# A change to a kernel

A Trainium2 kernel in Tile. Each change is traced through the code before it is run; then its result is given, and at the end why.

## The reference

~~~python
import math
import jax, jax.numpy as jnp
from jax import lax
import numpy as np
D_MODEL = 2048
BATCH = 1
SEQ = 256
DEPTH = 2
N_MIXERS = 2
N_HEADS = 8
HEAD_DIM_QK = 128
HEAD_DIM_V = 256
Q_BLOCK = 128
D_RNN = D_MODEL
N_RNN_BLOCKS = 8
RNN_BLOCK = D_RNN // N_RNN_BLOCKS
CONV_WIDTH = 4
RG_C = 8.0
D_FF = 4 * D_MODEL
D_PLE = 256
N_ATTN = (DEPTH + 1) // 2
N_REC = DEPTH // 2
EPS = 1e-6
kernel_name = 'hybrid_diffattn_rglru_sqrelu_ple'
def rmsnorm(x, g):
    xf = x.astype(jnp.float32)
    y = xf * lax.rsqrt(jnp.mean(xf * xf, axis=-1, keepdims=True) + EPS)
    return (y * g.astype(jnp.float32)).astype(x.dtype)
def lambda_init(layer_idx):
    return 0.8 - 0.6 * math.exp(-0.3 * layer_idx)
def diff_attention(xn, w_qkv, g_q, g_k, lam_q1, lam_k1, lam_q2, lam_k2, g_sub, w_o, lam0):
    B, S, _ = xn.shape
    nq = N_HEADS * 2 * HEAD_DIM_QK
    qkv = xn @ w_qkv
    q, k, v = jnp.split(qkv, [nq, 2 * nq], axis=-1)
    q = rmsnorm(q.reshape(B, S, N_HEADS, 2, HEAD_DIM_QK), g_q)
    k = rmsnorm(k.reshape(B, S, N_HEADS, 2, HEAD_DIM_QK), g_k)
    v = v.reshape(B, S, N_HEADS, HEAD_DIM_V)
    lam = (jnp.exp(jnp.sum(lam_q1.astype(jnp.float32) * lam_k1.astype(jnp.float32)))
           - jnp.exp(jnp.sum(lam_q2.astype(jnp.float32) * lam_k2.astype(jnp.float32)))
           + lam0)
    slopes = jnp.exp2(-8.0 * jnp.arange(1, N_HEADS + 1, dtype=jnp.float32) / N_HEADS)
    scale = HEAD_DIM_QK ** -0.5
    n_blk = S // Q_BLOCK
    qb = q.reshape(B, n_blk, Q_BLOCK, N_HEADS, 2, HEAD_DIM_QK).transpose(1, 0, 2, 3, 4, 5)
    k_pos = jnp.arange(S)
    def block(args):
        q_blk, start = args
        s = jnp.einsum('bqhcd,bkhcd->bhcqk', q_blk, k,
                       preferred_element_type=jnp.float32) * scale
        q_pos = start + jnp.arange(Q_BLOCK)
        dist = (q_pos[:, None] - k_pos[None, :]).astype(jnp.float32)
        s = s - slopes[None, :, None, None, None] * dist
        s = jnp.where(dist >= 0, s, -jnp.inf)
        pr = jax.nn.softmax(s, axis=-1)
        attn = pr[:, :, 0] - lam * pr[:, :, 1]
        return jnp.einsum('bhqk,bkhd->bqhd', attn, v,
                          preferred_element_type=jnp.float32)
    o = lax.map(block, (qb, jnp.arange(n_blk) * Q_BLOCK))
    o = o.transpose(1, 0, 2, 3, 4).reshape(B, S, N_HEADS, HEAD_DIM_V)
    o = rmsnorm(o, g_sub) * (1.0 - lam0)
    return o.reshape(B, S, N_HEADS * HEAD_DIM_V).astype(xn.dtype) @ w_o
def rglru_block(xn, w_in, conv_w, conv_b, w_ga, b_ga, w_gx, b_gx, lam, w_o):
    B, S, _ = xn.shape
    u = xn @ w_in
    gate, xr = jnp.split(u, 2, axis=-1)
    y = jax.nn.gelu(gate, approximate=True)
    xc = lax.conv_general_dilated(
        xr, conv_w[:, None, :].astype(xr.dtype), window_strides=(1,),
        padding=[(CONV_WIDTH - 1, 0)], dimension_numbers=('NWC', 'WIO', 'NWC'),
        feature_group_count=D_RNN) + conv_b
    xb = xc.reshape(B, S, N_RNN_BLOCKS, RNN_BLOCK)
    r = jax.nn.sigmoid((jnp.einsum('bsni,nij->bsnj', xb, w_ga).reshape(B, S, D_RNN)
                        + b_ga).astype(jnp.float32))
    ig = jax.nn.sigmoid((jnp.einsum('bsni,nij->bsnj', xb, w_gx).reshape(B, S, D_RNN)
                         + b_gx).astype(jnp.float32))
    log_a = -RG_C * r * jax.nn.softplus(-lam.astype(jnp.float32))
    a = jnp.exp(log_a)
    b = jnp.sqrt(-jnp.expm1(2.0 * log_a)) * (ig * xc.astype(jnp.float32))
    def combine(left, right):
        a1, b1 = left
        a2, b2 = right
        return a1 * a2, a2 * b1 + b2
    _, h = lax.associative_scan(combine, (a, b), axis=1)
    return (h.astype(xn.dtype) * y) @ w_o
def sqrelu_mlp(xn, w_up, w_down):
    return jnp.square(jax.nn.relu(xn @ w_up)) @ w_down
def setup_inputs(seed: int = 0) -> dict:
    key = jax.random.key(seed)
    ks = jax.random.split(key, 32)
    f32 = jnp.float32
    D, H, DK, DV = D_MODEL, N_HEADS, HEAD_DIM_QK, HEAD_DIM_V
    def nrm(k, shape, scale):
        return jax.random.normal(k, shape, f32) * scale
    def gain(k, shape):
        return 1.0 + 0.05 * jax.random.normal(k, shape, f32)
    a_c = jax.random.uniform(ks[20], (N_REC, D_RNN), f32, 0.9, 0.999)
    s = a_c ** (1.0 / RG_C)
    lam_rec = jnp.log(s) - jnp.log1p(-s)
    return {
        'x': jax.random.normal(ks[0], (BATCH, SEQ, D), f32),
        'p': jax.random.normal(ks[1], (DEPTH, BATCH, SEQ, D_PLE), f32),
        'g_mix': gain(ks[2], (DEPTH, D)),
        'g_mlp': gain(ks[3], (DEPTH, D)),
        'g_ple': gain(ks[4], (DEPTH, D)),
        'w_qkv': nrm(ks[5], (N_ATTN, D, 4 * H * DK + H * DV), D ** -0.5),
        'g_q': gain(ks[6], (N_ATTN, DK)),
        'g_k': gain(ks[7], (N_ATTN, DK)),
        'lam_q1': nrm(ks[8], (N_ATTN, DK), 0.1),
        'lam_k1': nrm(ks[9], (N_ATTN, DK), 0.1),
        'lam_q2': nrm(ks[10], (N_ATTN, DK), 0.1),
        'lam_k2': nrm(ks[11], (N_ATTN, DK), 0.1),
        'g_sub': gain(ks[12], (N_ATTN, DV)),
        'w_o_attn': nrm(ks[13], (N_ATTN, H * DV, D), (H * DV) ** -0.5),
        'w_in_rec': nrm(ks[14], (N_REC, D, 2 * D_RNN), D ** -0.5),
        'conv_w': nrm(ks[15], (N_REC, CONV_WIDTH, D_RNN), CONV_WIDTH ** -0.5),
        'conv_b': nrm(ks[16], (N_REC, D_RNN), 0.01),
        'w_gate_a': nrm(ks[17], (N_REC, N_RNN_BLOCKS, RNN_BLOCK, RNN_BLOCK), RNN_BLOCK ** -0.5),
        'b_gate_a': nrm(ks[18], (N_REC, D_RNN), 0.01),
        'w_gate_x': nrm(ks[19], (N_REC, N_RNN_BLOCKS, RNN_BLOCK, RNN_BLOCK), RNN_BLOCK ** -0.5),
        'b_gate_x': nrm(ks[21], (N_REC, D_RNN), 0.01),
        'lam_rec': lam_rec,
        'w_o_rec': nrm(ks[22], (N_REC, D_RNN, D), D_RNN ** -0.5),
        'w_up': nrm(ks[23], (DEPTH, D, D_FF), D ** -0.5),
        'w_down': nrm(ks[24], (DEPTH, D_FF, D), D_FF ** -0.5),
        'w_ple_proj': nrm(ks[25], (DEPTH, D_PLE, D), D_PLE ** -0.5),
        'w_ple_gate': nrm(ks[26], (DEPTH, D, D), D ** -0.5),
    }
def reference(x, p, g_mix, g_mlp, g_ple, w_qkv, g_q, g_k, lam_q1, lam_k1, lam_q2,
              lam_k2, g_sub, w_o_attn, w_in_rec, conv_w, conv_b, w_gate_a, b_gate_a,
              w_gate_x, b_gate_x, lam_rec, w_o_rec, w_up, w_down, w_ple_proj,
              w_ple_gate):
    h = x
    for i in range(DEPTH):
        xn = rmsnorm(h, g_mix[i])
        j = i // N_MIXERS
        if i % N_MIXERS == 0:
            mix = diff_attention(xn, w_qkv[j], g_q[j], g_k[j], lam_q1[j], lam_k1[j],
                                 lam_q2[j], lam_k2[j], g_sub[j], w_o_attn[j],
                                 lambda_init(i))
        else:
            mix = rglru_block(xn, w_in_rec[j], conv_w[j], conv_b[j], w_gate_a[j],
                              b_gate_a[j], w_gate_x[j], b_gate_x[j], lam_rec[j],
                              w_o_rec[j])
        h = h + mix
        h = h + sqrelu_mlp(rmsnorm(h, g_mlp[i]), w_up[i], w_down[i])
        ple_gate = jax.nn.sigmoid(rmsnorm(h, g_ple[i]) @ w_ple_gate[i])
        h = h + ple_gate * (p[i] @ w_ple_proj[i])
    return h
_drawn_inputs = setup_inputs
def setup_inputs(seed=0):
    import zlib
    import numpy as np
    out = dict(_drawn_inputs(seed))
    spreads = {}
    factors = {'g_ple': 7.817, 'conv_b': 4.552, 'b_gate_a': 64.0, 'b_gate_x': 30.094}
    for name, (base, spread) in spreads.items():
        noise = np.random.default_rng([zlib.crc32(name.encode()), seed]).standard_normal(out[name].shape)
        drawn = base * np.exp(spread * noise) if base else spread * noise
        out[name] = __import__('jax').numpy.asarray(drawn.astype(out[name].dtype))
    for name, factor in factors.items():
        out[name] = (out[name] * factor).astype(out[name].dtype)
    return out
~~~

## The kernel

This version passes the check below.

~~~python
import math
from contextlib import ExitStack
import concourse.bass as bass
import concourse.tile as tile
from concourse import mybir
from concourse.masks import make_identity
from concourse._compat import with_exitstack
F32 = mybir.dt.float32
F32R = mybir.dt.float32r
AF = mybir.ActivationFunctionType
ALU = mybir.AluOpType
AX = mybir.AxisListType
ENG = mybir.EngineType
PSUM = bass.MemoryType.PSUM
P = 128
D = 2048
SEQ = 256
NT = SEQ // P
NH = 8
DK = 128
DV = 256
DFF = 4 * D
DPLE = 256
NB = 512
EPS = 1e-6
KT_D = D // P
KC = 4
SK = 2
W_RAW = 3
W_SPLIT = 4
GW_AT = 3
GELU_C = math.sqrt(2.0 / math.pi)
NEG = -3.0e38
def lambda_init(i):
    return 0.8 - 0.6 * math.exp(-0.3 * i)
class Chunk:
    def __init__(self, src, nk):
        self.nk, self.raw, self.pre = nk, None, None
        self.pieces = [(lambda raw: raw[:, :nk], src)]
class Sub:
    own = None
    def __init__(self, chunk, k0):
        self.chunk, self.k0, self.hi, self.lo = chunk, k0, None, None
class Group:
    def __init__(self, w, k0, nk, n0, lhs, evict, flip=False):
        self.lhs, self.evict, self.nk, self.flip, self.subs, self.pre = lhs, evict, nk, flip, [], {}
        for c in range(0, nk, KC):
            n = min(KC, nk - c)
            r0 = (k0 + c) * P
            src = w[r0 : r0 + n * P, n0 : n0 + NB].rearrange("(c p) n -> p c n", p=P)
            ch = Chunk(src, n)
            self.subs += [Sub(ch, s) for s in range(0, n, SK)]
@with_exitstack
def trunk_kernel(ctx: ExitStack, tc, a, out):
    nc = tc.nc
    cp = ctx.enter_context(tc.tile_pool(name="cp", bufs=1))
    wraw = ctx.enter_context(tc.tile_pool(name="wraw", bufs=W_RAW))
    wsp = ctx.enter_context(tc.tile_pool(name="wsp", bufs=W_SPLIT))
    xp = ctx.enter_context(tc.tile_pool(name="xp", bufs=2))
    wk = ctx.enter_context(tc.tile_pool(name="wk", bufs=2))
    def t4(shape, dtype=F32):
        return wk.tile(shape, dtype, tag="t4", name="t4", bufs=3)
    def v4(shape, dtype=F32):
        return wk.tile(shape, dtype, tag="v4", name="v4", bufs=2)
    def t2(shape, dtype=F32):
        return wk.tile(shape, dtype, tag="t2", name="t2", bufs=3)
    def t1(shape, dtype=F32):
        return wk.tile(shape, dtype, tag="t1", name="t1", bufs=3)
    def big(shape, dtype=F32):
        return wk.tile(shape, dtype, tag="big", name="big", bufs=4)
    sm = ctx.enter_context(tc.tile_pool(name="sm", bufs=4))
    ps_acc = ctx.enter_context(tc.tile_pool(name="ps_acc", bufs=6, space=PSUM))
    ps_tp = ctx.enter_context(tc.tile_pool(name="ps_tp", bufs=2, space=PSUM))
    def psum(shape):
        return ps_acc.tile(shape, F32, tag="acc", name="acc")
    x = a["x"][0]
    p = a["p"]
    o_v = out[0].rearrange("(t p) d -> p t d", p=P)
    state = {"tick": 0}
    pending = []
    def defer(delay, fn):
        pending.append((state["tick"] + delay, len(pending), fn))
    def run_due(everything=False):
        while True:
            due = [e for e in pending if everything or e[0] <= state["tick"]]
            if not due:
                return
            for e in due:
                pending.remove(e)
                e[2]()
    h = cp.tile([P, NT, D], F32, name="h")
    x_v = x.rearrange("(t p) d -> p t d", p=P)
    def load_x(c0, n):
        nc.sync.dma_start(h[:, :, c0 : c0 + n], x_v[:, :, c0 : c0 + n])
    ident = cp.tile([P, P], F32, name="ident")
    make_identity(nc, ident)
    mhalf = cp.tile([P, 8], F32, name="mhalf")
    nc.gpsimd.memset(mhalf, -0.5)
    rows_g = t1([P, P])
    rows_a = t1([P, P])
    rows_b = t1([P, P])
    def vec_rows(v):
        return v.rearrange("l (c q) -> (l c) q", q=P)
    def load_rows(rows, names, queue=nc.gpsimd):
        at = 0
        for nm in names:
            v = vec_rows(a[nm]) if nm != "conv_w" else vec_rows(a[nm][0])
            queue.dma_start(rows[at : at + v.shape[0]], v)
            at += v.shape[0]
        return at
    def columns(rows, cols):
        n = cols.shape[1]
        tp = ps_tp.tile([P, NB], F32, name="tp")
        nc.tensor.transpose(tp[:, :n], rows[:n], ident[:n, :n])
        nc.vector.tensor_copy(cols, tp[:, :n])
    G_MIX, G_MLP, G_PLE = 0, 32, 64
    ng, na, nv = 32, 68, 128
    cols_g = cp.tile([P, ng], F32, name="cols_g")
    cols_a = cp.tile([P, na], F32, name="cols_a")
    cols_b = cp.tile([P, nv], F32, name="cols_b")
    load_rows(rows_g, ("g_mix",), nc.scalar)
    warm = sm.tile([P, 8], F32, name="warm", bufs=1)
    def gain(i):
        return cols_g[:, i : i + 1] if i < ng else cols_a[:, i - ng : i - ng + 1]
    g_sub = cols_a[:, 66:68]
    conv_w = cols_b[:, 0:64]
    conv_b = cols_b[:, 64:80]
    b_ga = cols_b[:, 80:96]
    b_gx = cols_b[:, 96:112]
    lam_r = cols_b[:, 112:128]
    LAM0 = lambda_init(0)
    gqs = cp.tile([P, 1], F32, name="gqs")
    gks = cols_a[:, 65:66]
    gss = cp.tile([P, 2], F32, name="gss")
    neg_lam = cp.tile([P, 1], F32, name="neg_lam")
    mtab = cp.tile([P, NT, SEQ], F32, name="mtab")
    def const_loads():
        load_rows(rows_a, ("g_mlp", "g_ple", "g_q", "g_k", "g_sub"))
        load_rows(rows_b, ("conv_w", "conv_b", "b_gate_a", "b_gate_x", "lam_rec"))
    def const_columns():
        columns(rows_a, cols_a)
        columns(rows_b, cols_b)
        nc.vector.tensor_scalar_mul(gqs, cols_a[:, 64:65], DK**-0.5)
        nc.vector.tensor_scalar_mul(gss, g_sub, 1.0 - LAM0)
    def lam_setup():
        lamv = t2([P, 4, DK])
        for i, nm in enumerate(("lam_q1", "lam_k1", "lam_q2", "lam_k2")):
            nc.gpsimd.dma_start(lamv[:, i], a[nm][0].partition_broadcast(P))
        def finish():
            lamm = t1([P, 2, DK])
            nc.vector.tensor_tensor(lamm, lamv[:, 0::2], lamv[:, 1::2], op=ALU.mult)
            lams = sm.tile([P, 2], F32, name="lams", bufs=1)
            nc.vector.tensor_reduce(lams, lamm, axis=AX.X, op=ALU.add)
            lame = sm.tile([P, 2], F32, name="lame", bufs=1)
            nc.scalar.activation(lame, lams, AF.Exp)
            nc.vector.tensor_tensor(neg_lam, lame[:, 1:2], lame[:, 0:1], op=ALU.subtract)
            nc.vector.tensor_scalar(neg_lam, neg_lam, LAM0, None, op0=ALU.subtract)
        defer(4, finish)
    def mask_setup():
        nc.gpsimd.iota(
            mtab, pattern=[[-P, NT], [1, SEQ]], base=0, channel_multiplier=-1, allow_small_or_imprecise_dtypes=True
        )
        nc.gpsimd.affine_select(
            mtab, mtab, pattern=[[P, NT], [-1, SEQ]], compare_op=ALU.is_ge, fill=NEG, base=0, channel_multiplier=1
        )
    sp8 = cp.tile([P, 16], F32, name="sp8")
    nsp8 = cp.tile([P, 16], F32, name="nsp8")
    def softplus_setup():
        def t(nm):
            return sm.tile([P, 16], F32, name=nm, bufs=1)
        neg, ab, u, s, s2, acc, ser = (t("sf" + c) for c in "nausqce")
        nc.vector.tensor_scalar_mul(neg, lam_r, -1.0)
        nc.vector.tensor_tensor(ab, lam_r, neg, op=ALU.max)
        nc.scalar.activation(u, ab, AF.Exp, scale=-1.0)
        nc.vector.tensor_scalar_add(s, u, 2.0)
        nc.vector.reciprocal(s, s)
        nc.vector.tensor_tensor(s, s, u, op=ALU.mult)
        nc.vector.tensor_tensor(s2, s, s, op=ALU.mult)
        nc.vector.tensor_scalar(acc, s2, 1.0 / 19, 1.0 / 17, op0=ALU.mult, op1=ALU.add)
        for d in (15, 13, 11, 9, 7, 5, 3, 1):
            nc.vector.tensor_tensor(acc, acc, s2, op=ALU.mult)
            nc.vector.tensor_scalar_add(acc, acc, 1.0 / d)
        nc.vector.scalar_tensor_tensor(ser, in0=acc, scalar=2.0, in1=s, op0=ALU.mult, op1=ALU.mult)
        nc.vector.scalar_tensor_tensor(ser, in0=neg, scalar=0.0, in1=ser, op0=ALU.max, op1=ALU.add)
        nc.vector.tensor_scalar_mul(sp8, ser, 8.0)
        nc.vector.tensor_scalar_mul(nsp8, ser, -8.0)
    def mm3(ps, lh, ll, rh, rl, start, stop):
        nc.tensor.matmul(ps, lhsT=lh, rhs=rh, start=start, stop=False)
        nc.tensor.matmul(ps, lhsT=lh, rhs=rl, start=False, stop=False)
        nc.tensor.matmul(ps, lhsT=ll, rhs=rh, start=False, stop=stop)
    def split(hi, lo, src):
        nc.scalar.copy(hi, src)
        nc.vector.tensor_tensor(lo, src, hi.bitcast(F32), op=ALU.subtract)
    def split_scaled(hi, lo, src, scale):
        nc.scalar.activation(hi, src, AF.Copy, scale=scale)
        nc.vector.scalar_tensor_tensor(lo, in0=src, scalar=scale, in1=hi.bitcast(F32), op0=ALU.mult, op1=ALU.subtract)
    def rstd(ss, n, width, name):
        m = sm.tile([P, n], F32, name=name + "_m")
        nc.gpsimd.tensor_scalar(m, ss, 1.0 / width, EPS, op0=ALU.mult, op1=ALU.add)
        r = sm.tile([P, n], F32, name=name + "_r")
        nc.gpsimd.tensor_tensor(r, m, mhalf[:, :n], op=ALU.pow)
        return r
    def x32(shape):
        return xp.tile(shape, F32R, tag="x32", name="x32")
    class Operand:
        def __init__(self, hi, lo):
            self.hi, self.lo = hi, lo
        def lhs(self, kt, t):
            return self.hi[:, kt, t * P : (t + 1) * P], self.lo[:, kt, t * P : (t + 1) * P]
    class Wide(Operand):
        def __init__(self):
            self.both = x32([P, KT_D, 2, SEQ])
            self.hi, self.lo = self.both[:, :, 0], self.both[:, :, 1]
    class Norm(Wide):
        def __init__(self, gcol):
            super().__init__()
            self.g = gcol
            self.ss = sm.tile([P, NT, D // NB], F32, name="n_ss", bufs=2)
            self.r = self.r2 = None
        def stat(self, nb):
            for t in range(NT):
                junk = t2([P, NB])
                nc.scalar.activation(
                    junk, h[:, t, nb * NB : (nb + 1) * NB], AF.Square, accum_out=self.ss[:, t, nb : nb + 1]
                )
            if nb == D // NB - 1:
                tot = sm.tile([P, NT], F32, name="n_tot", bufs=2)
                nc.vector.tensor_reduce(tot, self.ss, axis=AX.X, op=ALU.add)
                self.r = rstd(tot, NT, D, "n")
                self.r2 = sm.tile([P, NT], F32, name="n_r2", bufs=2)
                nc.gpsimd.tensor_tensor(self.r2, self.r, self.r, op=ALU.mult)
        def transpose(self, nb, b):
            tp = ps_tp.tile([P, 2, SEQ], F32, name="tp")
            k0 = nb * 4 + b * 2
            for i in range(2):
                for t in range(NT):
                    nc.tensor.transpose(
                        tp[:, i, t * P : (t + 1) * P], h[:, t, (k0 + i) * P : (k0 + i + 1) * P], ident
                    )
            for i in range(2):
                split_scaled(self.hi[:, k0 + i], self.lo[:, k0 + i], tp[:, i], gain(self.g + k0 + i))
        def rt(self, t):
            return self.r[:, t : t + 1]
        def feed(self, nb):
            self.stat(nb)
            for b in range(2):
                defer(1 + b, lambda b=b: self.transpose(nb, b))
    def stream(groups):
        subs = [s for g in groups for s in g.subs]
        chunks = []
        for s in subs:
            if not chunks or chunks[-1] is not s.chunk:
                chunks.append(s.chunk)
        cidx = {id(c): i for i, c in enumerate(chunks)}
        done = {"load": 0, "split": 0}
        def load_to(i):
            while done["load"] < min(i + 1, len(chunks)):
                c = chunks[done["load"]]
                c.raw = wraw.tile([P, KC, NB], F32, name="w_raw")
                if c.pre is not None:
                    c.pre()
                for dst, src in c.pieces:
                    if callable(src):
                        src()
                    else:
                        nc.sync.dma_start(dst(c.raw), src)
                done["load"] += 1
        def split_to(i):
            while done["split"] < min(i + 1, len(subs)):
                s = subs[done["split"]]
                load_to(cidx[id(s.chunk)])
                if s.own is not None:
                    s.own(s)
                else:
                    s.hi = wsp.tile([P, SK, NB], F32R, name="w_hi")
                    s.lo = wsp.tile([P, SK, NB], F32R, name="w_lo")
                    split(s.hi, s.lo, s.chunk.raw[:, s.k0 : s.k0 + SK])
                done["split"] += 1
        j = 0
        for g in groups:
            acc = [psum([P, NB]) for _ in range(4 if g.flip else NT)]
            kt = 0
            for i, s in enumerate(g.subs):
                load_to(cidx[id(s.chunk)] + W_RAW - 1)
                if i in g.pre:
                    g.pre[i](split_to)
                split_to(j + W_SPLIT - 1)
                j += 1
                if s.own is not None:
                    continue
                if g.flip:
                    x = g.lhs()
                    for f in range(4):
                        fs = slice(f * P, (f + 1) * P)
                        for kk in range(SK):
                            k = kt + kk
                            parts = [
                                (acc[f][:, :SEQ], s.lo[:, kk, fs], x.hi[:, k]),
                                (acc[f], s.hi[:, kk, fs], x.both[:, k].rearrange("p a t -> p (a t)")),
                            ]
                            if k == 0:
                                parts.reverse()
                            for n, (o, lh, rh) in enumerate(parts):
                                nc.tensor.matmul(
                                    o, lhsT=lh, rhs=rh, start=k == 0 and n == 0, stop=k == g.nk - 1 and n == 1
                                )
                else:
                    for t in range(NT):
                        for kk in range(SK):
                            k = kt + kk
                            lh, ll = g.lhs(k, t)
                            mm3(acc[t], lh, ll, s.hi[:, kk], s.lo[:, kk], k == 0, k == g.nk - 1)
                kt += SK
                state["tick"] += 1
                run_due()
            g.evict(acc)
        run_due(everything=True)
    groups = []
    pT = {}
    def p_setup(l):
        p_sb = t2([P, NT, DPLE])
        nc.gpsimd.dma_start(p_sb, p[l, 0].rearrange("(t q) d -> q t d", q=P))
        pT[l] = Operand(*(wk.tile([P, 2, SEQ], F32R, name="pT" + c, bufs=1) for c in "hl"))
        def transpose():
            tp = ps_tp.tile([P, 2, SEQ], F32, name="tp")
            for k in range(2):
                for t in range(NT):
                    nc.tensor.transpose(tp[:, k, t * P : (t + 1) * P], p_sb[:, t, k * P : (k + 1) * P], ident)
            split(pT[l].hi, pT[l].lo, tp)
        defer(4, transpose)
    n0 = Norm(G_MIX)
    attnT = [[big([P, 4, 3, P], F32R) for _ in range(2)] for _ in range(2)]
    qk = {}
    def qk_evict(which, hp):
        def evict(acc):
            qn = t4([P, NT, NB])
            for t in range(NT):
                nc.scalar.activation(qn[:, t], acc[t], AF.Copy, scale=n0.rt(t))
            ss = sm.tile([P, NT * 4], F32, name="q_ss")
            for t in range(NT):
                sq = t2([P, 4, DK])
                nc.scalar.activation(sq, acc[t], AF.Square, scale=n0.rt(t))
                nc.vector.tensor_reduce(ss[:, t * 4 : t * 4 + 4], sq, axis=AX.X, op=ALU.add)
            r = rstd(ss, NT * 4, DK, "q")
            def normalize():
                q8 = qn.rearrange("p t (g d) -> p (t g) d", d=DK)
                nc.vector.tensor_tensor(q8, q8, r.unsqueeze(2).broadcast_to([P, NT * 4, DK]), op=ALU.mult)
            defer(1, normalize)
            w = 0 if which == "q" else 2
            def transpose(b):
                if "t" not in qk:
                    qk["t"] = x32([P, 2, 4, 4, SEQ])
                hl = qk["t"][:, hp % 2, :, 2 * b : 2 * b + 2]
                tp = ps_tp.tile([P, 2, SEQ], F32, name="tp")
                for i in range(2):
                    g = 2 * b + i
                    for t in range(NT):
                        nc.tensor.transpose(tp[:, i, t * P : (t + 1) * P], qn[:, t, g * DK : (g + 1) * DK], ident)
                split_scaled(hl[:, w], hl[:, w + 1], tp, gqs if which == "q" else gks)
            for b in range(2):
                defer(3 + b, lambda b=b: transpose(b))
            if which == "k":
                defer(5, lambda: scores(hp))
        return evict
    def softmax(ps, heads, t, nk):
        n = len(heads)
        s = t2([P, n, 2, nk])
        for i, hd in enumerate(heads):
            nc.vector.scalar_tensor_tensor(
                s[:, i],
                in0=mtab[:, t, :nk].unsqueeze(1).broadcast_to([P, 2, nk]),
                scalar=2.0 ** -(hd + 1),
                in1=ps[:, i],
                op0=ALU.mult,
                op1=ALU.add,
            )
        s2 = s.rearrange("p n c k -> p (n c) k")
        nm = sm.tile([P, 2 * n], F32, name="nm")
        nc.vector.tensor_reduce(nm, s2, axis=AX.X, op=ALU.max)
        nc.vector.tensor_scalar_mul(nm, nm, -1.0)
        z = sm.tile([P, n, 2], F32, name="z")
        zf = z.rearrange("p n c -> p (n c)")
        for i in range(2 * n):
            nc.scalar.activation(s2[:, i], s2[:, i], AF.Exp, bias=nm[:, i : i + 1], accum_out=zf[:, i : i + 1])
        nc.vector.reciprocal(zf, zf)
        nc.vector.tensor_scalar_mul(z[:, :, 1], z[:, :, 1], neg_lam)
        at = t1([P, n, nk])
        for i in range(n):
            nc.vector.tensor_scalar_mul(s[:, i, 1], s[:, i, 1], z[:, i, 1:2])
            nc.vector.scalar_tensor_tensor(
                at[:, i], in0=s[:, i, 0], scalar=z[:, i, 0:1], in1=s[:, i, 1], op0=ALU.mult, op1=ALU.add
            )
        return at
    def scores(hp):
        qkv = qk["t"][:, hp % 2]
        q, k = Operand(qkv[:, 0], qkv[:, 1]), Operand(qkv[:, 2], qkv[:, 3])
        heads = (2 * hp, 2 * hp + 1)
        at0, at1 = [], [None, None]
        def dot(ps, g, t, nk):
            ts = slice(t * P, (t + 1) * P)
            mm3(ps, q.hi[:, g, ts], q.lo[:, g, ts], k.hi[:, g, :nk], k.lo[:, g, :nk], True, True)
        def late(i):
            ps = psum([P, 1, 2, SEQ])
            for c in range(2):
                dot(ps[:, 0, c], 2 * i + c, 1, SEQ)
            at1[i] = softmax(ps, heads[i : i + 1], 1, SEQ)
        def early():
            ps = psum([P, 2, 2, P])
            for i in range(2):
                for c in range(2):
                    dot(ps[:, i, c], 2 * i + c, 0, P)
            at0.append(softmax(ps, heads, 0, P))
        def transpose(i):
            tp = ps_tp.tile([P, 4, P], F32, name="tp")
            nc.tensor.transpose(tp[:, 0], at0[0][:, i], ident)
            nc.tensor.transpose(tp[:, 1], at1[i][:, 0, :P], ident)
            nc.tensor.transpose(tp[:, 2], at1[i][:, 0, P:], ident)
            hd = heads[i]
            split(attnT[hd // 4][0][:, hd % 4], attnT[hd // 4][1][:, hd % 4], tp[:, :3])
        early()
        defer(1, lambda: late(0))
        defer(2, lambda: late(1))
        defer(4, lambda: transpose(0))
        defer(5, lambda: transpose(1))
    def v_evict(hp):
        def evict(acc):
            vh = v4([P, NT, NB], F32R)
            vl = v4([P, NT, NB], F32R)
            for t in range(NT):
                split_scaled(vh[:, t], vl[:, t], acc[t], n0.rt(t))
            on = t4([P, NT, 2, DV])
            def pv(t):
                ps = psum([P, 2, DV])
                for i in range(2):
                    hd = 2 * hp + i
                    blocks = [(0, 0)] if t == 0 else [(1, 0), (2, 1)]
                    for n, (b, kt) in enumerate(blocks):
                        vs = slice(i * DV, (i + 1) * DV)
                        ah, al = (at[:, hd % 4, b] for at in attnT[hd // 4])
                        mm3(ps[:, i], ah, al, vh[:, kt, vs], vl[:, kt, vs], n == 0, n == len(blocks) - 1)
                ss = sm.tile([P, 2], F32, name="o_ss")
                for i in range(2):
                    junk = t2([P, NB])
                    nc.scalar.activation(junk[:, :DV], ps[:, i], AF.Square, accum_out=ss[:, i : i + 1])
                r = rstd(ss, 2, DV, "o")
                def scale():
                    for i in range(2):
                        nc.vector.tensor_scalar_mul(on[:, t, i], ps[:, i], r[:, i : i + 1])
                defer(1, scale)
            def transpose(i):
                tp = ps_tp.tile([P, 2, SEQ], F32, name="tp")
                for hf in range(2):
                    for t in range(NT):
                        nc.tensor.transpose(
                            tp[:, hf, t * P : (t + 1) * P], on[:, t, i, hf * P : (hf + 1) * P], ident
                        )
                for hf in range(2):
                    kt = hp * 4 + 2 * i + hf
                    split_scaled(oT().hi[:, kt], oT().lo[:, kt], tp[:, hf], gss[:, hf : hf + 1])
            for t in range(NT):
                defer(1 + t, lambda t=t: pv(t))
            for i in range(2):
                defer(4 + i, lambda i=i: transpose(i))
        return evict
    def add_to_h(acc, nb, scale):
        for t in range(NT):
            hb = h[:, t, nb * NB : (nb + 1) * NB]
            if scale is None:
                nc.vector.tensor_tensor(hb, hb, acc[t], op=ALU.add)
            else:
                nc.vector.scalar_tensor_tensor(
                    hb, in0=acc[t], scalar=scale()[:, t : t + 1], in1=hb, op0=ALU.mult, op1=ALU.add
                )
    def residual_evict(nb, norm, scale=None):
        def evict(acc):
            add_to_h(acc, nb, scale)
            if norm is not None:
                norm().feed(nb)
        return evict
    def later(make):
        box = []
        def get():
            if not box:
                box.append(make())
            return box[0]
        return get
    w_qkv = a["w_qkv"][0]
    for hp in range(4):
        groups.append(Group(w_qkv, 0, KT_D, hp * NB, n0.lhs, qk_evict("q", hp)))
        groups.append(Group(w_qkv, 0, KT_D, D + hp * NB, n0.lhs, qk_evict("k", hp)))
    for hp in range(4):
        groups.append(Group(w_qkv, 0, KT_D, 2 * D + hp * NB, n0.lhs, v_evict(hp)))
    oT = later(Wide)
    n_mlp0 = later(lambda: Norm(G_MLP))
    for nb in range(4):
        groups.append(Group(a["w_o_attn"][0], 0, KT_D, nb * NB, lambda kt, t: oT().lhs(kt, t), residual_evict(nb, n_mlp0)))
    FC = 1024
    NFC = DFF // FC
    FKT = FC // P
    def mlp(l, norm_in, norm_out):
        hid = {}
        def up_evict(c, half):
            def evict(acc):
                if half == 0:
                    hid[c] = Operand(big([P, FKT, SEQ], F32R), big([P, FKT, SEQ], F32R))
                for b in range(2):
                    u = t2([P, 2, SEQ])
                    for i in range(2):
                        ps = acc[2 * b + i]
                        other = t1([P, SEQ])
                        nc.scalar.copy(other, ps[:, SEQ:])
                        nc.vector.tensor_tensor(u[:, i], ps[:, :SEQ], other, op=ALU.add)
                    nc.vector.scalar_tensor_tensor(u, in0=u, scalar=0.0, in1=u, op0=ALU.max, op1=ALU.mult)
                    ks = slice(half * 4 + 2 * b, half * 4 + 2 * b + 2)
                    split(hid[c].hi[:, ks], hid[c].lo[:, ks], u)
            return evict
        def up(c):
            for half in range(2):
                groups.append(
                    Group(a["w_up"][l], 0, KT_D, c * FC + half * NB, norm_in, up_evict(c, half), flip=True)
                )
        def down(c):
            for nb in range(4):
                groups.append(
                    Group(
                        a["w_down"][l], c * FKT, FKT, nb * NB, lambda kt, t, c=c: hid[c].lhs(kt, t),
                        residual_evict(nb, norm_out if c == NFC - 1 else None, lambda: norm_in().r2),
                    )
                )
        up(0)
        for c in range(1, NFC):
            up(c)
            down(c - 1)
        down(NFC - 1)
    def ple(l, norm_in, norm_out):
        pps, sgs = {}, {}
        def pp_evict(nb):
            def evict(acc):
                pps[nb] = v4([P, NT, NB])
                for t in range(NT):
                    nc.scalar.copy(pps[nb][:, t], acc[t])
            return evict
        def gate(acc, nb, t):
            nc.scalar.activation(sgs[nb][:, t], acc[t], AF.Sigmoid, scale=norm_in().rt(t))
        def gate_evict(nb):
            def evict(acc):
                sgs[nb] = t4([P, NT, NB])
                for t in range(NT):
                    gate(acc, nb, t)
                if nb in pps:
                    add(pps[nb], nb)
                if nb == 3 and l == 0:
                    defer(8, lambda: p_setup(1))
            return evict
        def add(pp, nb):
            for t in range(NT):
                hb = h[:, t, nb * NB : (nb + 1) * NB]
                sg = sgs[nb][:, t]
                nc.vector.tensor_tensor(sg, sg, pp[t] if isinstance(pp, list) else pp[:, t], op=ALU.mult)
                nc.vector.tensor_tensor(hb, hb, sg, op=ALU.add)
                if norm_out is None:
                    nc.sync.dma_start(o_v[:, t, nb * NB : (nb + 1) * NB], hb)
            if norm_out is not None:
                norm_out().feed(nb)
        for nb in range(4):
            g = Group(a["w_ple_gate"][l], 0, KT_D, nb * NB, lambda kt, t: norm_in().lhs(kt, t), gate_evict(nb))
            last = norm_out is None and nb == 3
            pp = Group(
                a["w_ple_proj"][l], 0, 2, nb * NB, lambda kt, t: pT[l].lhs(kt, t),
                (lambda acc: add(acc, 3)) if last else pp_evict(nb),
            )
            groups.extend([g, pp] if last else [pp, g])
    n_ple0 = later(lambda: Norm(G_PLE))
    mlp(0, n_mlp0, n_ple0)
    n_mix1 = later(lambda: Norm(G_MIX + 16))
    ple(0, n_ple0, n_mix1)
    w_in = a["w_in_rec"][0]
    rg = {}
    yT = later(Wide)
    def rg_tiles():
        if not rg:
            rg["h"] = [big([P, 8, SEQ]) for _ in range(2)]
            rg["r"], rg["th"] = big([P, 8, SEQ]), big([P, 8, SEQ])
        return rg
    def gate_weights():
        w = yT().both[:, 8:16]
        return w[:, :, 0], w[:, :, 1]
    def xr_evict(nb):
        half = nb // 2
        def evict(acc):
            rg_tiles()
            xr = t4([P, NT, NB])
            for t in range(NT):
                nc.scalar.activation(xr[:, t], acc[t], AF.Copy, scale=n_mix1().rt(t))
            xt = t4([P, 4, SEQ + 3])
            nc.gpsimd.memset(xt[:, :, 0:3], 0.0)
            xc = t4([P, 4, SEQ])
            xch = v4([P, 4, SEQ], F32R)
            xcl = v4([P, 4, SEQ], F32R)
            def conv(b):
                cs = slice(2 * b, 2 * b + 2)
                tp = ps_tp.tile([P, 2, SEQ], F32, name="tp")
                for i in range(2):
                    for t in range(NT):
                        c0 = (2 * b + i) * P
                        nc.tensor.transpose(tp[:, i, t * P : (t + 1) * P], xr[:, t, c0 : c0 + P], ident)
                nc.scalar.copy(xt[:, cs, 3:], tp)
                for i in range(2):
                    c = 2 * b + i
                    ct = nb * 4 + c
                    nc.scalar.activation(
                        xc[:, c], tp[:, i], AF.Identity, scale=conv_w[:, 48 + ct : 49 + ct], bias=conv_b[:, ct : ct + 1]
                    )
                    for j in range(3):
                        nc.vector.scalar_tensor_tensor(
                            xc[:, c], in0=xt[:, c, j : j + SEQ], scalar=conv_w[:, j * 16 + ct : j * 16 + ct + 1],
                            in1=xc[:, c], op0=ALU.mult, op1=ALU.add,
                        )
                split(xch[:, cs], xcl[:, cs], xc[:, cs])
            def gates(c):
                gh, gl = gate_weights()
                n, jt = c // 2, c % 2
                ct = nb * 4 + c
                cc = ct % 8
                ps = psum([P, 2, SEQ])
                js = slice(jt * P, (jt + 1) * P)
                for g in range(2):
                    for k in range(2):
                        e = n * 4 + g * 2 + k
                        mm3(ps[:, g], gh[:, e, js], gl[:, e, js], xch[:, 2 * n + k], xcl[:, 2 * n + k], k == 0, k == 1)
                r, th, hx = rg["r"][:, cc], rg["th"][:, cc], rg["h"][half][:, cc]
                nc.scalar.activation(r, ps[:, 0], AF.Sigmoid, bias=b_ga[:, ct : ct + 1])
                ig = t1([P, SEQ])
                nc.scalar.activation(ig, ps[:, 1], AF.Sigmoid, bias=b_gx[:, ct : ct + 1])
                nc.scalar.activation(th, r, AF.Tanh, scale=sp8[:, ct : ct + 1])
                nc.vector.tensor_tensor(hx, ig, xc[:, c], op=ALU.mult)
            for b in range(2):
                defer(1 + b, lambda b=b: conv(b))
            for c in range(4):
                defer(5 - nb % 2 + c, lambda c=c: gates(c))
            if nb % 2 == 1:
                for n, fn in enumerate(recur(half)):
                    defer(8 + n, fn)
        return evict
    def recur(half):
        def decay(q):
            for c in range(4 * q, 4 * q + 4):
                ct = half * 8 + c
                nc.scalar.activation(rg["r"][:, c], rg["r"][:, c], AF.Exp, scale=nsp8[:, ct : ct + 1])
        def square(q):
            qs = slice(2 * q, 2 * q + 2)
            r, th = rg["r"][:, qs], rg["th"][:, qs]
            a2 = t2([P, 2, SEQ])
            nc.scalar.activation(a2, r, AF.Square)
            nc.vector.scalar_tensor_tensor(th, in0=a2, scalar=1.0, in1=th, op0=ALU.add, op1=ALU.mult)
        def root(q):
            qs = slice(4 * q, 4 * q + 4)
            th = rg["th"][:, qs]
            nc.scalar.activation(th, th, AF.Sqrt)
            nc.vector.tensor_tensor(th, th, rg["h"][half][:, qs], op=ALU.mult)
        def scan(q):
            for c in range(4 * q, 4 * q + 4):
                nc.vector.tensor_tensor_scan(
                    out=rg["h"][half][:, c], data0=rg["r"][:, c], data1=rg["th"][:, c], initial=0.0,
                    op0=ALU.mult, op1=ALU.add,
                )
        return [
            lambda: decay(0),
            lambda: decay(1),
            lambda: [square(q) for q in range(4)],
            lambda: [root(q) for q in range(2)],
            lambda: [scan(q) for q in range(2)],
        ]
    def gelu_evict(nb):
        def evict(acc):
            y = t4([P, NT, NB])
            for t in range(NT):
                rt = n_mix1().rt(t)
                g = t2([P, NB])
                nc.scalar.activation(g, acc[t], AF.Copy, scale=rt)
                z = t2([P, NB])
                nc.scalar.activation(z, acc[t], AF.Square, scale=rt)
                nc.scalar.activation(z, z, AF.Copy, scale=0.044715, bias=1.0)
                nc.vector.tensor_tensor(z, z, g, op=ALU.mult)
                nc.scalar.activation(z, z, AF.Tanh, scale=GELU_C)
                nc.vector.scalar_tensor_tensor(y[:, t], in0=z, scalar=1.0, in1=g, op0=ALU.add, op1=ALU.mult)
            def transpose(b):
                tp = ps_tp.tile([P, 2, SEQ], F32, name="tp")
                for i in range(2):
                    for t in range(NT):
                        c0 = (2 * b + i) * P
                        nc.tensor.transpose(tp[:, i, t * P : (t + 1) * P], y[:, t, c0 : c0 + P], ident)
                ks = slice(nb * 4 + 2 * b, nb * 4 + 2 * b + 2)
                hk = rg["h"][nb // 2][:, (nb % 2) * 4 + 2 * b : (nb % 2) * 4 + 2 * b + 2]
                hy = t2([P, 2, SEQ])
                nc.vector.scalar_tensor_tensor(hy, in0=tp, scalar=0.5, in1=hk, op0=ALU.mult, op1=ALU.mult)
                split(yT().hi[:, ks], yT().lo[:, ks], hy)
            for b in range(2):
                defer(2 + b, lambda b=b: transpose(b))
        return evict
    def gate_chunk(nb):
        ch = Chunk(None, KC)
        v = lambda raw: raw.rearrange("p k n -> p (k n)").rearrange("p (n g k j) -> p n g k j", n=2, g=2, k=2)
        ch.pieces = [
            (
                lambda raw, n=n, g=g: v(raw)[:, n, g],
                a[nm][0, 2 * nb + n].rearrange("(k q) j -> q k j", q=P),
            )
            for g, nm in enumerate(("w_gate_a", "w_gate_x"))
            for n in range(2)
        ]
        subs = [Sub(ch, k) for k in range(0, KC, SK)]
        def own(s):
            es = slice(2 * s.k0, 2 * s.k0 + 4)
            gh, gl = gate_weights()
            split(gh[:, es], gl[:, es], s.chunk.raw[:, s.k0 : s.k0 + SK].rearrange("p k (e j) -> p (k e) j", e=2))
        for s in subs:
            s.own = own
        return subs
    rec = [Group(w_in, 0, KT_D, D + nb * NB, lambda kt, t: n_mix1().lhs(kt, t), xr_evict(nb)) for nb in range(4)]
    rec += [Group(w_in, 0, KT_D, nb * NB, lambda kt, t: n_mix1().lhs(kt, t), gelu_evict(nb)) for nb in range(4)]
    for nb in range(4):
        g = rec[nb + 1]
        s0, s1 = gate_chunk(nb)
        g.subs = g.subs[:GW_AT] + [s0] + g.subs[GW_AT : GW_AT + 2] + [s1] + g.subs[GW_AT + 2 :]
    groups.extend(rec)
    n_mlp1 = later(lambda: Norm(G_MLP + 16))
    for nb in range(4):
        groups.append(Group(a["w_o_rec"][0], 0, KT_D, nb * NB, lambda kt, t: yT().lhs(kt, t), residual_evict(nb, n_mlp1)))
    n_ple1 = later(lambda: Norm(G_PLE + 16))
    mlp(1, n_mlp1, n_ple1)
    ple(1, n_ple1, None)
    first = groups[0]
    chunks = [first.subs[i].chunk for i in range(0, len(first.subs), KC // SK)]
    w0 = w_qkv[: KC * P, :NB].rearrange("(c p) n -> p c n", p=P)
    chunks[0].pieces = []
    for k in range(0, KC, SK):
        chunks[0].pieces += [
            (None, lambda k=k: load_x(k * P, SK * P)),
            (lambda raw, k=k: raw[:, k : k + SK], w0[:, k : k + SK]),
        ]
    for i in range(1, 4):
        chunks[i].pre = lambda i=i: load_x(i * NB, NB)
    def feed_x(i):
        n0.transpose(i // 2, i % 2)
        if i % 2 == 1:
            n0.stat(i // 2)
    first.pre = {i: (lambda _, i=i: feed_x(i + 1)) for i in range(7)}
    def begin(split_to):
        with tc.manual_schedule(engines={ENG.DVE, ENG.Activation, ENG.PE}):
            nc.scalar.activation(warm, mhalf, AF.Copy)
            columns(rows_g, cols_g)
            for i in range(2):
                feed_x(i)
                split_to(i)
    first.pre[0] = begin
    defer(1, const_loads)
    defer(3, mask_setup)
    defer(5, const_columns)
    defer(9, lam_setup)
    defer(12, softplus_setup)
    defer(40, lambda: p_setup(0))
    stream(groups)
_INS = [
    "x", "p", "g_mix", "g_mlp", "g_ple", "w_qkv", "g_q", "g_k", "lam_q1", "lam_k1", "lam_q2", "lam_k2", "g_sub",
    "w_o_attn", "w_in_rec", "conv_w", "conv_b", "w_gate_a", "b_gate_a", "w_gate_x", "b_gate_x", "lam_rec", "w_o_rec",
    "w_up", "w_down", "w_ple_proj", "w_ple_gate",
]
_OUTS = [((1, SEQ, D), "float32")]
def kernel(**inputs):
    import numpy as _np
    import concourse.bacc as _bacc
    import concourse.tile as _tile
    from concourse import mybir as _mybir
    from concourse.bass_utils import run_bass_kernel_spmd as _run
    nc = _bacc.Bacc("TRN2", target_bir_lowering=False, num_devices=1)
    arrays, args = {}, {}
    for name in _INS:
        v = _np.ascontiguousarray(inputs[name])
        arrays[f"in_{name}_dram"] = v
        args[name] = nc.dram_tensor(f"in_{name}_dram", v.shape, _mybir.dt.from_np(v.dtype), kind="ExternalInput").ap()
    shape, dtype = _OUTS[0]
    out = nc.dram_tensor("out_0_dram", shape, _mybir.dt.from_np(_np.dtype(dtype)), kind="ExternalOutput").ap()
    with _tile.TileContext(nc) as tc:
        trunk_kernel(tc, args, out)
    r = _run(nc, [arrays], core_ids=[0])
    return r.results[0]["out_0_dram"]
~~~

## The check

Each version is built for the chip and then run in the instruction-level simulator with its race detector on. The run must end, and the outputs must be finite and agree with the reference within bounds. A version can fail by a data race, a semaphore race, a deadlock, NaN or inf, wrong values, a read of memory that it has not written, or a refusal by the build. The simulator fills memory that was never written with NaN and refuses most reads of bytes that still belong to an earlier tile. Tile gives a tile its slot at its first write; tiles of one tag take their slots in the order in which the code first writes them, while other ready work may be reordered; a deadlock over slots is found when the kernel is built. The race detector takes semaphore waits and drains, with what follows from them, as order. Queue order serves between TensorE's matmuls and transposes, except in the row-tile case below; on another engine it does not order a compute instruction's write after an earlier compute instruction's read, whatever the distance. It also counts as data races, when nothing orders them, two engines on one PSUM bank and 32-partition quadrant, reads included; two matmuls from different row tiles of one tiling mode into one bank and quadrant; and two Pool instructions in which different Q7 cores both read or both write the same 16 partitions, the cores being counted from each operand's start partition. A wait on an engine's compute instruction covers its earlier compute instructions. Most reads of SBUF or PSUM bytes last written under another tensor's name are refused, padding included.

## Change 1, to the kernel above

~~~diff
--- before.py
+++ after.py
@@ -28,7 +28,7 @@
 SK = 2
 W_RAW = 3
 W_SPLIT = 4
-GW_AT = 3
+GW_AT = 2
 GELU_C = math.sqrt(2.0 / math.pi)
 NEG = -3.0e38
 def lambda_init(i):
@@ -637,10 +637,10 @@
             for b in range(2):
                 defer(1 + b, lambda b=b: conv(b))
             for c in range(4):
-                defer(5 - nb % 2 + c, lambda c=c: gates(c))
+                defer(4 + c, lambda c=c: gates(c))
             if nb % 2 == 1:
                 for n, fn in enumerate(recur(half)):
-                    defer(8 + n, fn)
+                    defer(9 + n, fn)
         return evict
     def recur(half):
         def decay(q):
@@ -667,9 +667,11 @@
         return [
             lambda: decay(0),
             lambda: decay(1),
-            lambda: [square(q) for q in range(4)],
-            lambda: [root(q) for q in range(2)],
-            lambda: [scan(q) for q in range(2)],
+            lambda: [square(0), square(1)],
+            lambda: [square(2), square(3)],
+            lambda: root(0),
+            lambda: [root(1), scan(0)],
+            lambda: scan(1),
         ]
     def gelu_evict(nb):
         def evict(acc):
@@ -696,7 +698,7 @@
                 nc.vector.scalar_tensor_tensor(hy, in0=tp, scalar=0.5, in1=hk, op0=ALU.mult, op1=ALU.mult)
                 split(yT().hi[:, ks], yT().lo[:, ks], hy)
             for b in range(2):
-                defer(2 + b, lambda b=b: transpose(b))
+                defer((6 if nb == 2 else 2) + b, lambda b=b: transpose(b))
         return evict
     def gate_chunk(nb):
         ch = Chunk(None, KC)
@@ -719,8 +721,9 @@
         return subs
     rec = [Group(w_in, 0, KT_D, D + nb * NB, lambda kt, t: n_mix1().lhs(kt, t), xr_evict(nb)) for nb in range(4)]
     rec += [Group(w_in, 0, KT_D, nb * NB, lambda kt, t: n_mix1().lhs(kt, t), gelu_evict(nb)) for nb in range(4)]
-    for nb in range(4):
-        g = rec[nb + 1]
+    rec = [rec[i] for i in (0, 1, 4, 2, 5, 3, 6, 7)]
+    for nb, at in enumerate((1, 2, 4, 6)):
+        g = rec[at]
         s0, s1 = gate_chunk(nb)
         g.subs = g.subs[:GW_AT] + [s0] + g.subs[GW_AT : GW_AT + 2] + [s1] + g.subs[GW_AT + 2 :]
     groups.extend(rec)
~~~

### Trace

1. The diff, hunk by hunk.
 - `GW_AT` 3 → 2: moves where the two gate-weight subs enter a group's `subs`. It touches the `w_raw` order and the `yT` tile.
 - `gates` delay becomes `4 + c`, and the recur delay becomes `9 + n`. They touch `xch`/`xcl` (v4), `xc` (t4), PSUM "acc" and the `rg` tiles.
 - `recur` returns seven steps instead of five: the squares and roots are spread out, with `scan(0)` at n=5 and `scan(1)` at n=6.
 - The gelu `transpose` delay is 6+b for nb=2 and stays 2+b otherwise.
 - `rec` is permuted by (0,1,4,2,5,3,6,7), and gate chunks go to groups 1, 2, 4, 6.

2. Ticks. `KT_D`=16 and `SK`=2 give eight ordinary subs per group. An own sub reaches `continue` before `state["tick"] += 1`. Each group is therefore 8 ticks, and `g.evict(acc)` follows the eighth. With the xr0 evict at tick 0, the order xr0, xr1, ge0, xr2, ge1, xr3, ge2, ge3 gives evicts at 0, 8, 16, 24, 32, 40, 48, 56. Entries due at one tick run in `pending` order, which is insertion order.

3. Does the new `GW_AT` starve `w_raw` of its three slots? The subs are c0,c0,g,c1,c1,g,c2,c2,c3,c3, so the chunk list is c0(0), g(1), c1(2), g(3), c2(4), c3(5), and `cidx[g]`=3. Splitting the first g sub happens at the last sub of the previous group (3 ahead) and calls `load_to(3)`. Before load 2 the previous c3's splits are already issued. Before load 3 both c0 splits are issued. At the own position i=2, `load_to(5)` runs: load 1 has no reader, and c1's subs 3 and 4 are already split. The second g sub then reads load 3. Load 6 comes at i=6 and takes load 3's slot after that read. Every reader stands before the write that takes its slot, so no cycle appears. The g chunk is loaded twice, with the same bytes.

4. Are gate weights written before `gates` reads them? For nb=0, `own` writes entries 0:4 before the xr0 evict and 4:8 at i=2 of xr1, which follows tick 2. `gates(0)` runs at tick 4 and reads e=0..3; `gates(2)` runs at 6 and reads e=4..7. For nb=3 the chunk sits in `rec[6]`=ge2: entries 0:4 are written before the xr3 evict at 40, and 4:8 after tick 42, with gates at 44..47. For nb=1 in ge0 and nb=2 in ge1 the offsets are the same. The next chunk's first split is at the last sub of a later group, past the last gates at +7. Closed.

5. Gate weights occupy `yT().both[:, 8:16]`. Does gelu output overwrite them early? ge0 writes kt 0..3 and ge1 kt 4..7. ge2 writes kt 8..11 at ticks 54 and 55, after the last gate read at 47. ge3 writes kt 12..15 at 58 and 59, and `w_o_rec`'s first group reads kt 12 in its seventh sub, before tick 63. No overlap in code order.

6. t4 has three buffers. xr1 takes three at tick 8: `xr` and `xt` have their last reads at 10, and `xc` at 15. `y` of ge0 at 16 takes the oldest, read by 19. xr2 takes three more at 24, and their reads end at 31. `y` of ge1 comes at 32 and is read by 35. xr3 at 40 ends at 47; `y` of ge2 at 48 is read by 55, and `y` of ge3 comes at 56. No write overtakes a reader. v4's `xch`/`xcl` are last read at +7, before the next evict of either kind.

7. The shared `rg["r"]` and `rg["th"]`: half 0 is finished with them at its last scan, 8+9+6=23. Half 1's first gates are at 24+4=28. Closed.

8. Half 1's scan against ge2 and ge3. The xr3 evict at 40 puts the decays at 49 and 50, squares at 51 and 52, `root(0)` at 53, `root(1)` with `scan(0)` at 54, and `scan(1)` at 55. ge2's `transpose(0)` is at 48+6=54, inserted later than the scan entry, so it runs after it. It reads `rg["h"][1][:, 0:2]`, which is scanned. `transpose(1)` at 55 reads 2:4, also scanned. ge3 at 58 and 59 reads 4:8, scanned at 55. This closes on insertion order.

9. Half 0's scan against ge0: does the same distance hold? The xr1 evict is at 8. Decays fall at 17 and 18, squares at 19 and 20, `root(0)` at 21, `scan(0)` at 22 and `scan(1)` at 23. The ge0 evict is at 16. Its delay is `(6 if nb == 2 else 2) + b`, so with nb=0 the transposes run at 18 and 19. They read `hk = rg["h"][0][:, 2 * b : 2 * b + 2]`, that is c=0..3. The writer in force is `gates`' `nc.vector.tensor_tensor(hx, ig, xc[:, c], op=ALU.mult)`, issued at ticks 4..7. `scan(0)`, which turns those bytes into the recurrence output, is traced three or more ticks later. The dependence tracker follows trace order: it makes the later scan wait for this read, so the stale value is kept on every schedule.

10. Size of that error. Channels 0..511 of `yT` (kt 0..3) hold gelu(gate)·ig·xc, where gelu(gate)·h is wanted. The missing sqrt(1-a²) factor and the running sum with a near 0.9 to 1 change these at order one. A quarter of `w_o_rec`'s contraction is wrong, and it enters `h` in layer 1. The values are finite, since `ig` is a sigmoid and `xc` a convolution. The bytes were written under the same tensor's name, so neither NaN nor a refused read arises.

11. ge1: evict at 32, transposes at 34 and 35, reading `rg["h"][0][:, 4:8]`, scanned at 23. Correct.

12. Weighing. Slots, gate weights and tile lifetimes close, and the accesses are ordered by the generated waits. The one certain fault is step 9: ge0's transposes take `h` before the half-0 scan. The run should finish with finite outputs that miss the reference.

Verdict before the run: it gives wrong values (chance of passing: 3 in 100).

### Result

The version gave wrong values.

~~~text
output 0 (1, 256, 2048): relative error 2.209e-01 (under 2e-2 is asked for); farthest at (0, 81, 633): -1.8256175518035889 for 2.141824722290039
~~~

## Trying a fix

Step 9 found this: relative error 2.209e-01 with finite values, as at (0, 81, 633), fits `gelu_evict(0)` reading `rg["h"][0]` before `scan(0)`. The repair must delay ge0's two transposes to that scan; the delay condition covers only `nb == 2`. The new group order can stay.

~~~diff
--- before.py
+++ after.py
@@ -699,5 +699,5 @@
                 split(yT().hi[:, ks], yT().lo[:, ks], hy)
             for b in range(2):
-                defer((6 if nb == 2 else 2) + b, lambda b=b: transpose(b))
+                defer((6 if nb % 2 == 0 else 2) + b, lambda b=b: transpose(b))
         return evict
     def gate_chunk(nb):
~~~

The ge0 transposes move to ticks 22 and 23. At 22 `scan(0)` was inserted at tick 8 and precedes the transpose inserted at 16, so channels 0:4 are scanned. `y` is read until 23, before xr2's evict at 24 takes t4 slots, and kt 0..3 miss the gate weights. ge1, ge2 and ge3 keep their sound distances. The remaining risk is a smaller error masked by this one. Chance of passing: 94 in 100.

The patched version passed the check.

The pass confirms that a delay of 6 for ge0's transposes cures the fault; the smaller masked error that the forecast allowed for did not show. The patched version was not run on a chip. The patch gives up the early slot of those transposes and keeps `y` in use until 23; the rest of the change stays. ge1 and ge3 need no such mend. No run tested the change's other hunks singly.

## Why change 1 failed

The deciding rule is that Tile keeps dependences in the order in which the code issues accesses: the scan that overwrites those bytes of `rg["h"][0]` waits for the early read, so no race is reported. In the kernel before the change all four recurrent groups preceded the gelu groups, so the half-0 scans at 20 came long before the first transpose at 34. A chip would be harmed too: the program itself computes the wrong product.

The trace in hindsight. Step 9 decided it, and the patched version changes exactly the delay that it names. Step 10 foretold finite, order-one damage, which the size of the error fits. The patched version keeps the moved gate weights, the half-1 timing and the `w_raw` order, so its pass supports steps 3, 4, 5, 7, 8 and 11. Step 6 carries over with one difference: `y` of block 0 is now read until 23, still before the next three t4 tiles, which are first written from 24 on.

To carry over. When groups driven by tick delays are reordered, recompute for every pair of producer and consumer the tick of the final write that the read needs against each read. Tile preserves the order issued between conflicting accesses and does not report a read placed before that write.
